# A change to a kernel

A Trainium2 kernel in Tile. Each change is traced through the code before it is run; then its result is given, and at the end why.

## The inputs

From the reference program:

~~~python
D_MODEL = 1024
BATCH = 1
SEQ = 2048
DEPTH = 1
D_MIX = D_MODEL
CONV_CH = D_MIX // 2
CONV_WIDTH = 31
FOX_HEADS = 8
FOX_HEAD_DIM = 64
FOX_WIDTH = FOX_HEADS * FOX_HEAD_DIM
Q_BLOCK = 128
N_MEM = 256
MEM_HEADS = 4
MEM_HEAD_DIM = 128
MEM_INNER = MEM_HEADS * MEM_HEAD_DIM
D_FF = 4 * D_MODEL
EPS = 1e-6
NEG_INF = -1e30
IN_COLS = 2 * CONV_CH + 3 * FOX_WIDTH + FOX_HEADS
kernel_name = "hymba_conformer_fox_sandwich_memory"
_drawn_inputs = setup_inputs
def setup_inputs(seed: int = 0) -> dict:
    key = jax.random.key(seed)
    ks = jax.random.split(key, 24)
    nrm = lambda k, shape, fan_in: jax.random.normal(k, shape, jnp.float32) * (fan_in ** -0.5)
    gain = lambda k, shape: 1.0 + 0.05 * jax.random.normal(k, shape, jnp.float32)
    small = lambda k, shape: 0.02 * jax.random.normal(k, shape, jnp.float32)
    L = DEPTH
    return {
        "x": jax.random.normal(ks[0], (BATCH, SEQ, D_MODEL), jnp.float32),
        "mem": jax.random.normal(ks[1], (BATCH, N_MEM, D_MODEL), jnp.float32),
        "norm_mix_pre": gain(ks[2], (L, D_MODEL)),
        "norm_mix_post": gain(ks[3], (L, D_MODEL)),
        "w_in": nrm(ks[4], (L, D_MODEL, IN_COLS), D_MODEL),
        "b_forget": jax.random.uniform(ks[5], (L, FOX_HEADS), jnp.float32, 1.0, 5.0),
        "conv_w": nrm(ks[6], (L, CONV_WIDTH, CONV_CH), CONV_WIDTH),
        "conv_b": small(ks[7], (L, CONV_CH)),
        "conv_ln_g": gain(ks[8], (L, CONV_CH)),
        "conv_ln_b": small(ks[9], (L, CONV_CH)),
        "w_out": nrm(ks[10], (L, D_MIX, D_MODEL), D_MIX),
        "norm_mem_pre": gain(ks[11], (L, D_MODEL)),
        "norm_mem_post": gain(ks[12], (L, D_MODEL)),
        "norm_memkv": gain(ks[13], (L, D_MODEL)),
        "w_mq": nrm(ks[14], (L, D_MODEL, MEM_INNER), D_MODEL),
        "w_mk": nrm(ks[15], (L, D_MODEL, MEM_INNER), D_MODEL),
        "w_mv": nrm(ks[16], (L, D_MODEL, MEM_INNER), D_MODEL),
        "w_mo": nrm(ks[17], (L, MEM_INNER, D_MODEL), MEM_INNER),
        "norm_mlp_pre": gain(ks[18], (L, D_MODEL)),
        "norm_mlp_post": gain(ks[19], (L, D_MODEL)),
        "w_up": nrm(ks[20], (L, D_MODEL, D_FF), D_MODEL),
        "w_down": nrm(ks[21], (L, D_FF, D_MODEL), D_FF),
    }
def setup_inputs(seed=0):
    import zlib
    import numpy as np
    out = dict(_drawn_inputs(seed))
    spreads = {}
    factors = {'conv_ln_b': 4.148}
    for name, (base, spread) in spreads.items():
        noise = np.random.default_rng([zlib.crc32(name.encode()), seed]).standard_normal(out[name].shape)
        drawn = base * np.exp(spread * noise) if base else spread * noise
        out[name] = __import__('jax').numpy.asarray(drawn.astype(out[name].dtype))
    for name, factor in factors.items():
        out[name] = (out[name] * factor).astype(out[name].dtype)
    return out
~~~

## The kernel

This version passes the check below. Parts that the changes do not touch are left out, as marked.

~~~python
from contextlib import ExitStack, contextmanager
import numpy as np
import concourse.bass as bass
import concourse.tile as tile
from concourse import mybir
from concourse._compat import with_exitstack
from concourse.masks import make_identity
F32 = mybir.dt.float32
F32R = mybir.dt.float32r
AF = mybir.ActivationFunctionType
ALU = mybir.AluOpType
AX = mybir.AxisListType
PSUM = bass.MemoryType.PSUM
DRAM = bass.MemoryType.DRAM
P = 128
S = 2048
D = 1024
KT = D // P
TC = 512
NCH = S // TC
HALF = 1024
NH = 8
DH = 64
CONV = 31
PAD = CONV - 1
CCH = 512
NMEM = 256
MH = 4
DFF = 4096
EPS = 1e-6
NEG = -1e30
# ... lines 32 to 46 stand in the diff
    pinned = False
    def __init__(self, tc, engine):
        self.tc, self.engine = tc, engine
    def __getattr__(self, name):
        op = getattr(self.engine, name)
        def issue(*args, **kw):
            ins = op(*args, **kw)
# ... lines 54 to 57 left out
class Trunk:
    def __init__(self, ctx, tc, ins, out):
# ... lines 60 to 67 left out
        self.sb = pool("sb")
        self.pp = pool("ps", space=PSUM)
        self.dr = pool("dr", space=DRAM)
    def _t(self, pool, shape, dt, tag, bufs, name):
        self.n += 1
        return pool.tile(shape, dt, name=f"{name}_{self.n}", tag=tag, bufs=bufs)
    def tile(self, tag, shape, dt=F32, name="t"):
        return self._t(self.sb, shape, dt, tag, BUFS[tag], name)
    def ps(self, tag, shape=(P, TC)):
        return self._t(self.pp, list(shape), F32, tag, BUFS[tag], tag)
    def st(self, shape, dt=F32, name="st"):
        return self._t(self.sb, shape, dt, "st", 12, name)
    def dram(self, shape, dt=F32, name="d"):
        self.n += 1
        return self.dr.tile(shape, dt, name=f"{name}_{self.n}", tag=f"{name}_{self.n}")
# ... lines 83 to 88 left out
    def load(self, dst, src):
        self.nc.gpsimd.dma_start(dst, src)
    def store(self, dst, src):
        self.nc.sync.dma_start(dst, src)
    def add(self, out, a, b):
        self.v.tensor_tensor(out=out, in0=a, in1=b, op=ALU.add)
    def mul(self, out, a, b):
        self.v.tensor_tensor(out=out, in0=a, in1=b, op=ALU.mult)
    def split(self, hi, lo, x):
        self.a.copy(hi, x)
        self.v.tensor_tensor(out=lo, in0=x, in1=hi.bitcast(F32), op=ALU.subtract)
    def scaled_split(self, hi, lo, x, s):
        self.a.activation(hi, x, AF.Copy, scale=s)
# ... lines 102 to 105 left out
            raw = self.tile("wr", [P] + shape, F32, "wr")
# ... lines 107 to 116 left out
    def mm3(self, ps, lhs, rhs, first=True, last=True):
        mm = self.nc.tensor.matmul
        n = len(lhs)
        for j, ((ah, al), (bh, bl)) in enumerate(zip(lhs, rhs)):
            mm(ps, ah, bh, start=first and j == 0, stop=False)
            mm(ps, ah, bl, start=False, stop=False)
            mm(ps, al, bh, start=False, stop=last and j == n - 1)
# ... lines 124 to 132 left out
        ps = self.ps("stat")
# ... lines 134 to 136 left out
    def token_rstd(self, ss, mean):
        n = ss.shape[1] // P
        r = self.st([P, 4], name="rstd")[:, :n]
        self.a.activation(r, self.token_mean(ss, mean), AF.Sqrt, bias=self.eps, scale=1.0)
        self.v.reciprocal(r, r)
        return r
    def spread(self, r):
        n = r.shape[1]
        ps = self.ps("stat")
        for t in range(n):
            self.nc.tensor.matmul(ps[:, t * P : (t + 1) * P], r[:, t : t + 1].to_broadcast([P, P]), self.ident,
# ... lines 148 to 156 left out
    def setup(self):
        nc, i = self.nc, self.i
        ct = lambda shape, name, dt=F32: self.cpool.tile(shape, dt, name=name)
        self.ident = ct([P, P], "ident")
        make_identity(nc, self.ident)
        self.ones = ct([P, 1], "ones")
        self.v.memset(self.ones, 1.0)
        self.mean_d, self.mean_c = ct([P, 1], "mean_d"), ct([P, 1], "mean_c")
        self.v.memset(self.mean_d, 1.0 / D)
        self.v.memset(self.mean_c, 1.0 / CCH)
        self.eps = ct([P, 1], "eps")
        self.v.memset(self.eps, EPS)
        self.a.activation(self.st([P, 1], name="warm"), self.eps, AF.Sqrt)
        self.g = ct([P, 7, KT], "gains")
        self.cw = ct([P, 4, CONV], "convw")
        self.cvec = ct([P, 3, 4], "cvec")
# ... lines 173 to 186 stand in the diff
        self.d_x1 = [self.dram([P, KT, TC], name="dx1") for _ in range(NCH)]
        self.d_x2 = [self.dram([P, KT, TC], name="dx2") for _ in range(NCH)]
    def setup_late(self):
        nc, i = self.nc, self.i
        self.load(self.cw, i["conv_w"])
        self.load(self.cvec, i["cvec"])
        self.load(self.bf, i["b_forget"])
        z = self.tile("vs", [P, PAD], name="zpad")
# ... lines 195 to 200 stand in the diff
        yield 1
        self.a.copy(self.wf[:, :, 0:NH], raw)
        self.v.tensor_tensor(out=self.wf[:, :, 32 : 32 + NH], in0=raw,
                                in1=self.wf[:, :, 0:NH].bitcast(F32), op=ALU.subtract)
    def mem_load(self):
        m = self.tile("bk", [P, KT, NMEM], name="mem")
        self.load(m, self.i["mem"].rearrange("k p t -> p k t"))
        return m[:, :4], m[:, 4:]
    def x_load(self, c, dma, tag, parts=2):
        xs = [self.tile(tag, [P, 4, TC], name="x") for _ in range(2)]
        n = KT // parts
        for k in range(0, KT, n):
            dma(xs[k // 4][:, k % 4 : k % 4 + n],
                self.i["x"][k : k + n, :, c * TC : (c + 1) * TC].rearrange("k p t -> p k t"))
        return xs
    def normed(self, xs, g, w, stag, out=None, tags=None):
        ss = self.tile(stag, [P, w], name="nss")
        for k in range(KT):
            self.square_sum(ss, xs[k // 4][:, k % 4], k == 0, stag)
# ... lines 220 to 224 left out
        sp = self.halves(out, xs, w, tags) if tags else iter(())
        for k in range(KT):
            x = xs[k // 4][:, k % 4]
            self.v.scalar_tensor_tensor(out=x, in0=x, scalar=g[:, k : k + 1], in1=r,
                                        op0=ALU.mult, op1=ALU.mult)
            if k % 2:
                if k > 1:
                    next(sp, None)
                yield 1.2
        for _ in sp:
            pass
    def halves(self, out, xs, w, tags):
        hl = self.pair8(w, "h", tags)
        out.extend(self.ktiles(hl))
        for k in range(0, KT, 2):
            sl = slice(k % 4, k % 4 + 2)
            self.split(hl[0][k // 4][:, sl], hl[1][k // 4][:, sl], xs[k // 4][:, sl])
            yield 1.2
    def memory(self):
# ... lines 244 to 247 left out
        mk = self.tile("bk", [P, MH, 2, NMEM], F32R, name="mk")
        for h in range(MH):
            w = self.wtiles(i["w_mk"][h], SIDE)
            ps = self.ps("pt")
# ... lines 252 to 255 left out
        mv = self.tile("bk", [P, 2, 2, MH * P], F32R, name="mv")
        pss = [self.ps("sc") for _ in range(2)]
        for q in range(4):
            wh, wl = self.weight(i["w_mv"][q], [2, MH * P], g=SIDE)
            for t in range(2):
                sl = slice(t * P, (t + 1) * P)
# ... lines 262 to 268 left out
    def mix_in(self, h, ht, late, after):
# ... lines 270 to 285 left out
        for b in range(2):
            wv = []
            for q in range(2):
                wv.append([self.tile("mu", [P, 4, 256], F32R, name="wv") for _ in range(2)])
                self.weight(i["w_v"][b, q], [4, 256], wv[q])
            wk = [(wv[k // 4][0][:, k % 4], wv[k // 4][1][:, k % 4]) for k in range(KT)]
            for t in range(8):
                sl = slice((t % 4) * P, (t % 4 + 1) * P)
                ps = self.ps("mm")
                self.mm3(ps[:, :256], [(a[:, sl], bb[:, sl]) for a, bb in ht[t // 4]], wk)
                v = self.tile("ms", [P, 4, 2, DH], F32R, name="v")
                pv = ps[:, :256].rearrange("p (h d) -> p h d", d=DH)
                self.split(v[:, :, 0], v[:, :, 1], pv)
                self.store(
                    self.d_v[h][4 * b : 4 * b + 4, :, t].rearrange("h p d -> p h d"),
                    v.bitcast(F32).rearrange("p h l d -> p h (l d)"))
                yield 2.6
                if b == 1 and t == 3:
                    for _ in after:
                        pass
    def glu(self, h, t, ht):
# ... lines 307 to 311 left out
        for j in range(2):
            ps = self.ps("mm")
            self.mm3(ps, wg, ht[j])
            sig = self.tile("ms", [P, TC], name="sig")
# ... lines 316 to 318 left out
            self.mm3(ps, wa, ht[j])
            self.mul(sig, ps, sig)
            c = 2 * h + j
            self.store(self.d_u[t][:, PAD + c * TC : PAD + (c + 1) * TC], sig)
# ... lines 323 to 326 left out
    def qk(self, h, t, ht, base):
        w = self.wtiles(self.i["w_in"][base + t], SIDE if t == 0 and base == 12 else MAIN)
        for j in range(2):
            ps = self.ps("mm")
            self.mm3(ps, w, ht[j])
            yield 5.1
            o = self.tile("mu", [P, 2, TC], F32R, name="qk")
# ... lines 334 to 340 stand in the diff
        box = {}
        def tap(w):
            cw = self.cw[:, t, w : w + 1]
            if w == 0:
                box["u"] = u = self.tile("vs", [P, PAD + TC], name="cu")
                self.load(u, self.d_u[t][:, c * TC : (c + 1) * TC + PAD])
                box["a"] = a = self.tile("vs", [P, TC], name="acc")
                self.v.tensor_scalar(out=a, in0=u[:, :TC], scalar1=cw, scalar2=self.cvec[:, 0, t : t + 1],
                                     op0=ALU.mult, op1=ALU.add)
            else:
                a = box["a"]
                ins = self.v.scalar_tensor_tensor(out=a, in0=box["u"][:, w : w + TC], scalar=cw, in1=a,
                                                  op0=ALU.mult, op1=ALU.add)
                self.tc.keep_in_program_order(ins)
            if w == CONV - 1:
                self.store(self.d_cu[c][:, t], a)
        for w in range(CONV):
            self.bg.append((c, 0.66, lambda w=w: tap(w)))
    def conv_norm(self, a, tag):
        tot = self.tile(tag, [P, TC], name="tot")
        self.add(tot, a[:, 0], a[:, 1])
        self.add(tot, tot, a[:, 2])
        self.add(tot, tot, a[:, 3])
        yield SCHED["y4"]
        mu = self.ps("stat")
        self.nc.tensor.matmul(mu, self.ones[:, 0:1].to_broadcast([P, P]), tot, start=True, stop=True)
        ss = self.tile(tag, [P, TC], name="lss")
        for t in range(4):
            self.v.scalar_tensor_tensor(out=a[:, t], in0=mu, scalar=-1.0 / CCH, in1=a[:, t],
                                        op0=ALU.mult, op1=ALU.add)
# ... lines 371 to 375 left out
        for t in range(4):
            self.mul(a[:, t], a[:, t], r)
            self.a.activation(a[:, t], a[:, t], AF.Silu, bias=self.cvec[:, 2, t : t + 1],
                              scale=self.cvec[:, 1, t : t + 1])
            yield SCHED["y4"]
    def gate(self, h, ht):
        nc = self.nc
        W = HALF
        z, e, u, ln = [self.tile("mu", [NH, W], name="gate") for _ in range(4)]
        for j in range(2):
            ps = self.ps("mm")
            for k in range(KT):
                xh, xl = ht[j][k]
                nc.tensor.matmul(ps[: 32 + NH], self.wf[:, k], xh, start=k == 0, stop=False)
                nc.tensor.matmul(ps[: 32 + NH], self.wf[:, k], xl, start=False, stop=k == KT - 1)
            sl = slice(j * TC, (j + 1) * TC)
            self.a.copy(e[:, sl], ps[32 : 32 + NH])
            self.v.scalar_tensor_tensor(
                out=z[:, sl], in0=ps[:NH], scalar=self.bf, in1=e[:, sl], op0=ALU.add, op1=ALU.add)
            yield 3.5
        self.a.activation(e, z, AF.Abs)
        self.a.activation(e, e, AF.Exp, scale=-1.0)
        self.v.tensor_scalar(out=u, in0=e, scalar1=1.0, scalar2=None, op0=ALU.add)
        self.v.scalar_tensor_tensor(out=e, in0=u, scalar=-1.0, in1=e, op0=ALU.add, op1=ALU.subtract)
        self.a.activation(ln, u, AF.Ln)
        self.v.reciprocal(u, u)
        self.mul(e, e, u)
        self.v.tensor_tensor(out=ln, in0=ln, in1=e, op=ALU.subtract)
        self.v.tensor_scalar(out=z, in0=z, scalar1=0.0, scalar2=None, op0=ALU.min)
        self.v.tensor_tensor(out=ln, in0=ln, in1=z, op=ALU.subtract)
        self.v.tensor_tensor_scan(
            out=u, data0=self.ones[:NH, 0:1].to_broadcast([NH, W]), data1=ln,
# ... lines 408 to 452 stand in the diff
        nc.tensor.transpose(ps[:32, :P], flat, self.ident)
# ... lines 454 to 537 stand in the diff
    def residual(self, ys, ss, xs, dst):
        r = self.token_rstd(ss, self.mean_d)
        yield 1.5
        r = self.spread(r)
        yield 1
        for k in range(KT):
            y = ys[k // 4][:, k % 4]
            self.mul(y, y, r)
            self.add(y, y, xs[k // 4][:, k % 4])
            if k % 4 == 3:
                self.store(dst[:, k - 3 : k + 1], ys[k // 4])
            yield SCHED["y1"]
    def mix_out(self, c, g):
        nc, i = self.nc, self.i
        cu = self.tile(g["k"], [P, 4, TC], name="cu")
# ... lines 553 to 559 stand in the diff
        yield 1
        yield from self.conv_norm(cu, g["s"])
        hl = self.pair8(TC, "cat", [g["k"]] * 4)
        for b in range(2):
            if b == 1:
                self.mul(at, at, rb)
# ... lines 566 to 572 stand in the diff
            ps = self.ps(g["ps"])
            self.mm3(ps, w, kt)
            self.take_y(ps, ys, f, self.g[:, 1], ss, g["s"])
            yield 5.2
        xs = self.x_load(c, self.load, g["k"])
        yield from self.residual(ys, ss, xs, self.d_x1[c])
        h2 = self.pair8(TC, "h2", [g["k"]] * 4)
        s2 = self.tile(g["s"], [P, TC], name="s2s")
        for k in range(KT):
            x = ys[k // 4][:, k % 4]
            self.scaled_split(h2[0][k // 4][:, k % 4], h2[1][k // 4][:, k % 4], x, self.g[:, 2, k : k + 1])
            self.square_sum(s2, x, k == 0, g["s"])
            yield SCHED["y2"]
        sc = self.token_rstd(s2, self.mean_d)
        self.v.tensor_scalar(out=sc, in0=sc, scalar1=float(P) ** -0.5, scalar2=None, op0=ALU.mult)
        yield from self.cross(c, h2, sc, g)
# ... lines 589 to 595 stand in the diff
            self.mm3(ps, w, kt)
            self.split(q2[f // 2][:, f % 2, 0], q2[f // 2][:, f % 2, 1], ps)
            yield 5.2
        mk = self.tile(g["k"], [P, MH, 2, NMEM], F32R, name="mk2")
        self.load(mk, self.d_mk)
        mv = self.tile(g["k"], [P, 2, 2, MH * P], F32R, name="mv2")
        self.load(mv, self.d_mv)
        o2 = [self.tile(g["k"], [P, 2, 2, TC], F32R, name="mo") for _ in range(2)]
        os = []
        pend = None
        for hd in range(MH + 1):
            if hd < MH:
                q = q2[hd // 2][:, hd % 2]
                p = self.tile(g["u"], [P, 4, NMEM], name="mp")
                rsum = self.st([P, 4], name="rsum")
                for a in range(2):
                    ps = self.ps(g["ps"])
                    for b in range(2):
                        qsl = slice((2 * a + b) * P, (2 * a + b + 1) * P)
                        self.mm3(ps[:, b * NMEM : (b + 1) * NMEM], [(q[:, 0, qsl], q[:, 1, qsl])],
                                 [(mk[:, hd, 0], mk[:, hd, 1])])
                    mx = self.st([P, 2], name="mmx")
                    self.v.tensor_reduce(mx, ps.rearrange("p (b m) -> p b m", b=2), axis=AX.X, op=ALU.max)
                    self.v.scalar_tensor_tensor(out=mx, in0=mx, scalar=-1.0, in1=sc[:, 2 * a : 2 * a + 2],
                                                   op0=ALU.mult, op1=ALU.mult)
                    for b in range(2):
                        t = 2 * a + b
                        self.a.activation(p[:, t], ps[:, b * NMEM : (b + 1) * NMEM], AF.Exp,
                                             bias=mx[:, b : b + 1], scale=sc[:, t : t + 1],
                                             accum_out=rsum[:, t : t + 1])
# ... lines 626 to 631 left out
            if pend is not None:
                pp, ph = pend
                pts = []
                for m in range(2):
                    ps = self.ps(g["tp"])
                    for t in range(4):
                        nc.tensor.transpose(ps[:, t * P : (t + 1) * P], pp[:, t, m * P : (m + 1) * P], self.ident)
                    pt = self.tile(g["u2"], [P, 2, TC], F32R, name="mpt")
                    self.split(pt[:, 0], pt[:, 1], ps)
                    pts.append((pt[:, 0], pt[:, 1]))
                    yield 0.6
                ps = self.ps(g["pv"])
                dsl = slice(ph * P, (ph + 1) * P)
                self.mm3(ps, [(mv[:, m, 0, dsl], mv[:, m, 1, dsl]) for m in range(2)], pts)
                o = o2[ph // 2][:, ph % 2]
                self.split(o[:, 0], o[:, 1], ps)
                os.append((o[:, 0], o[:, 1]))
# ... lines 649 to 655 stand in the diff
            self.load(xs[b], self.d_x1[c][:, 4 * b : 4 * b + 4])
        for f2 in range(4):
            wh, wl = self.weight(i["w_mo"][f2], [2, MH, P], g=g)
            for e in range(2):
                f = 2 * f2 + e
                ps = self.ps(g["ps"])
                self.mm3(ps, [(wh[:, e, k], wl[:, e, k]) for k in range(MH)], os)
                self.take_y(ps, ys, f, self.g[:, 4], ss, g["s"])
                yield 2.6
        yield from self.residual(ys, ss, xs, self.d_x2[c])
        self.x2[c] = ys
    def mlp_prep(self, c):
        nc = self.nc
        xs = self.x2[c]
        hl = self.pair8(TC, "h3", ["mk"] * 4)
        ss = self.tile("ms", [P, TC], name="ss3")
        for k in range(KT):
            x = xs[k // 4][:, k % 4]
            self.scaled_split(hl[0][k // 4][:, k % 4], hl[1][k // 4][:, k % 4], x, self.g[:, 5, k : k + 1])
            self.square_sum(ss, x, k == 0, "ms")
            yield 1.3
        r4 = self.tile("row", [P, 4], name="r2")
        self.v.tensor_scalar(out=r4, in0=self.token_mean(ss, self.mean_d), scalar1=EPS, scalar2=None, op0=ALU.add)
        self.v.reciprocal(r4, r4)
        self.h3[c] = (self.ktiles(hl), r4)
        self.kept = self.x2.pop(c)
    def mlp(self, c, before=(), ahead=()):
        nc, i = self.nc, self.i
        before, ahead = iter(before), iter(ahead)
        ht, r4 = self.h3.pop(c)
        ys = [self.tile("mk", [P, 4, TC], name="yacc") for _ in range(2)]
        ssy = r2 = None
        def up(f):
            hid = self.tile("mu", [P, 2, TC], F32R, name="hid")
            w = self.wtiles(i["w_up"][f])
            ps = self.ps("mm")
            self.mm3(ps, w, ht)
            r = self.tile("ms", [P, TC], name="relu")
            self.a.activation(r, ps, AF.Relu)
            self.a.activation(r, r, AF.Square)
            self.split(hid[:, 0], hid[:, 1], r)
# ... lines 697 to 699 left out
        for f in range(5):
            hids.append(up(f))
            next(before, None)
            next(before, None)
            yield 5.2
        for _ in before:
            pass
        for blk in range(nb):
            cur, hids = hids[:4], hids[4:]
            if blk == nb - 1 and c == NCH - 1:
                yield from self.finale(c, cur, ys, r4)
                return
            if blk == nb - 1:
                r2 = self.tile("ms", [P, TC], name="r2b")
                self.a.copy(r2, self.spread(r4))
                ssy = self.tile("ms", [P, TC], name="ssy")
            for o2 in range(4):
                wh, wl = self.weight(i["w_down"][blk, o2], [2, 4, P])
                for e in range(2):
                    o = 2 * o2 + e
                    ps = self.ps("mm")
                    self.mm3(ps, [(wh[:, e, k], wl[:, e, k]) for k in range(4)], cur)
                    y = ys[o // 4][:, o % 4]
                    if blk == 0:
                        self.a.copy(y, ps)
                    else:
                        self.add(y, ps, y)
                    if blk == nb - 1:
                        self.mul(y, y, r2)
                        self.square_sum(ssy, y, o == 0, "ms")
                if blk == nb - 1:
                    for _ in range(3):
                        next(ahead, None)
                yield 5.2
            for f in range(4 * blk + 5, min(4 * blk + 9, DFF // P)):
                hids.append(up(f))
                yield 5.2
        for _ in ahead:
            pass
        self.fin[c] = (ys, ssy)
    def finale(self, c, cur, ys, r4):
        ws = []
        for o2 in range(4):
            w = self.tile("bk", [P, 2, 2, 4, P], F32R, name="wlast")
            ws.append(self.weight(self.i["w_down"][DFF // 512 - 1, o2], [2, 4, P], (w[:, 0], w[:, 1])))
        r2 = self.tile("ms", [P, TC], name="r2b")
        self.a.copy(r2, self.spread(r4))
        def out(sl, ssy):
            r = self.spread(self.token_rstd(ssy, self.mean_d))
            yield
            for f in range(KT):
                y = ys[f // 4][:, f % 4, sl]
                self.v.scalar_tensor_tensor(out=y, in0=y, scalar=self.g[:, 6, f : f + 1], in1=r,
                                            op0=ALU.mult, op1=ALU.mult)
                self.add(y, y, self.kept[f // 4][:, f % 4, sl])
                if f % 2:
                    dst = self.out[f - 1 : f + 1, :, c * TC + sl.start : c * TC + sl.stop]
                    self.store(dst.rearrange("k p t -> p k t"), ys[f // 4][:, f % 4 - 1 : f % 4 + 1, sl])
                yield
        prior = iter(())
        for b in range(TC // QB):
            sl = slice(b * QB, (b + 1) * QB)
            ssy = self.tile("ms", [P, QB], name="ssy")
            for o in range(KT):
                wh, wl = ws[o // 2]
                ps = self.ps("mm")[:, :QB]
                self.mm3(ps, [(wh[:, o % 2, k], wl[:, o % 2, k]) for k in range(4)],
                         [(h[:, sl], l[:, sl]) for h, l in cur])
                y = ys[o // 4][:, o % 4, sl]
                self.add(y, ps, y)
                self.mul(y, y, r2[:, sl])
                self.square_sum(ssy, y, o == 0, "ms")
                next(prior, None)
                yield 2.6
            for _ in prior:
                pass
            prior = out(sl, ssy)
        for _ in prior:
            pass
    def mlp_out(self, c):
        nc = self.nc
        ys, ssy = self.fin.pop(c)
        r = self.spread(self.token_rstd(ssy, self.mean_d))
        yield 1
        xs = []
        def fetch(f):
            xs.append(self.tile("ms", [P, TC], name="x2r"))
            self.load(xs[f], self.d_x2[c][:, f])
        fetch(0)
        for f in range(KT):
            if f + 1 < KT:
                fetch(f + 1)
            y = ys[f // 4][:, f % 4]
            self.v.scalar_tensor_tensor(out=y, in0=y, scalar=self.g[:, 6, f : f + 1], in1=r,
                                           op0=ALU.mult, op1=ALU.mult)
            self.add(y, y, xs[f])
# ... lines 796 to 803 left out
    def background(self, t):
        while self.bg and self.tb < t:
            _, cost, fn = self.bg.pop(0)
# ... lines 807 to 839 left out
    def run(self):
# ... lines 841 to 844 left out
        xs = self.x_load(0, nc.sync.dma_start, "mk", 4)
        nc.sync.dma_start(self.g, self.i["gains"])
        h = [[] for _ in range(NCH)]
        tags = ["mk"] * 4, ["mk", "mk", "bk", "bk"]
        n0 = self.normed(xs, self.g[:, 0], TC, "ms", h[0], tags[0])
        xs = [xs] + [None] * 3
        def norm(c, *to):
            xs[c] = self.x_load(c, nc.sync.dma_start if c == 1 else self.load, "bk")
            yield 1
            yield from self.normed(xs[c], self.g[:, 0], TC, "ms" if c == 1 else "bs", *to)
        def side():
            yield from self.memory()
            yield from norm(2)
            yield from norm(3)
        def halves(c):
            yield from self.halves(h[c], xs[c], TC, tags[c % 2])
        Engine.pinned = True
        late = self.setup_late()
        next(late)
        next(n0)
        n1 = norm(1, h[1], tags[1])
        m0 = self.mix_in(0, h[:2], n1, halves(2))
        next(m0)
        next(n0)
        next(n0)
        next(n0)
        next(m0)
        next(n1)
        self.drive(n0)
        self.drive(late)
        next(n1)
        for _ in range(4):
            next(m0)
        Engine.pinned = False
        self.drive(m0, side(), ratio=SCHED["r0"], bg=SCHED["a0"])
        done = set()
        def tail():
            for c in range(NCH):
                yield from self.attend(c)
# ... lines 884 to 890 stand in the diff
            while c not in done:
                next(side, None)
            yield from self.mlp_prep(c)
        m1 = self.mix_in(1, h[2:], halves(3), prep(0))
        self.drive(m1, side, ratio=SCHED["a1"], bg=SCHED["b1"], drain=False)
        self.drive(self.mlp(0, (), prep(1)), side, ratio=SCHED["m0"], bg=SCHED["bm"], drain=False)
        self.drive(self.mlp(1, self.mlp_out(0), prep(2)), side, ratio=SCHED["m1"], bg=SCHED["bm"], drain=False)
# ... lines 898 to 900 left out
def trunk_kernel(ctx: ExitStack, tc: tile.TileContext, *args):
    ins = dict(zip(_NAMES, args))
# ... lines 903 to 905 left out
def _layout(a):
# ... lines 907 to 910 left out
    def vec(v):
        return v.reshape(-1, P).T
    L = {}
    L["x"] = f["x"].T.reshape(KT, P, S)
    L["mem"] = f["mem"].T.reshape(KT, P, NMEM)
    L["gains"] = np.stack([vec(f[n]) for n in (
        "norm_mix_pre", "norm_mix_post", "norm_mem_pre", "norm_memkv", "norm_mem_post",
        "norm_mlp_pre", "norm_mlp_post")], axis=1)
    w = f["w_in"]
    L["w_in"] = cols(w[:, :2048])
    L["w_v"] = w[:, 2048:2560].reshape(2, 4, P, 2, 256).transpose(3, 0, 2, 1, 4)
    L["w_f"] = w[:, 2560:].reshape(KT, P, NH).transpose(1, 0, 2)
    L["b_forget"] = f["b_forget"].reshape(NH, 1)
    L["conv_w"] = f["conv_w"].reshape(CONV, 4, P).transpose(2, 1, 0)
    L["cvec"] = np.stack([vec(f[n]) for n in ("conv_b", "conv_ln_g", "conv_ln_b")], axis=1)
    L["w_out"] = cols(f["w_out"])
    L["w_mq"] = cols(f["w_mq"])
    L["w_mk"] = cols(f["w_mk"])
# ... lines 929 to 933 left out
def kernel(**inputs):
# ... lines 935 to 938 left out
    for name, a in _layout(inputs).items():
        arrays[f"in_{name}_dram"] = a
        args.append(nc.dram_tensor(f"in_{name}_dram", a.shape, mybir.dt.from_np(a.dtype), kind="ExternalInput").ap())
    args.append(nc.dram_tensor("out_0_dram", (KT, P, S), F32, kind="ExternalOutput").ap())
# ... lines 943 to 947 left out
~~~

## The check

Each version is built for the chip and then run in the instruction-level simulator with its race detector on. The run must end, and the outputs must be finite and agree with the reference within bounds. A version can fail by a data race, a semaphore race, a deadlock, NaN or inf, wrong values, a read of memory that it has not written, or a refusal by the build. The simulator fills memory that was never written with NaN and refuses most reads of bytes that still belong to an earlier tile. Tile gives a tile its slot at its first write; tiles of one tag take their slots in the order in which the code first writes them, while other ready work may be reordered; a deadlock over slots is found when the kernel is built.

## Change 1, to the kernel above

~~~diff
--- before.py
+++ after.py
@@ -32,15 +32,14 @@
 QB = 256
 BUFS = {
     "wr": 2, "wh": 2, "wl": 2, "xh": 1, "xl": 1,
-    "mk": 6, "bk": 7, "vk": 1,
+    "mk": 6, "bk": 7,
     "mu": 5, "bu": 2, "bp": 2,
-    "ms": 4, "bs": 3, "vs": 4,
+    "ms": 4, "bs": 3, "bq": 2, "ba": 2, "vs": 3,
     "row": 2,
     "mm": 2, "sc": 2, "pt": 2, "o": 1, "stat": 1,
 }
 MAIN = dict(k="mk", u="mu", u2="mu", s="ms", ps="mm", tp="mm", pv="mm", w=("wh", "wl"))
 SIDE = dict(k="bk", u="bu", u2="bp", s="bs", ps="sc", tp="pt", pv="o", w=("xh", "xl"))
-FIRST = dict(SIDE, rb="vk", y1="vk", q1="vk")
 SCHED = dict(hw=135, hb=117, hs=62.8, hm=39.2, r0=0.243, a0=0.35, a1=1.16, b1=0.186, m0=0.85, m1=0.986, m2=1.12,
            bm=0.161, y1=3.05, y2=2.3, y3=2.97, y4=1.95)
 class Engine:
@@ -173,14 +172,19 @@
         self.bf = ct([NH, 1], "bf")
         self.wf = ct([P, KT, 32 + NH], "wf", F32R)
         self.carry = ct([NH, 1], "carry")
+        self.mask = ct([P, TC], "mask")
+        nc.gpsimd.memset(self.mask, 0.0)
+        nc.gpsimd.affine_select(out=self.mask[:, TC - P :], in_=self.mask[:, TC - P :], pattern=[[-1, P]],
+                                compare_op=ALU.is_ge, fill=NEG, base=0, channel_multiplier=1)
         self.rs = {c: ct([P, NH, 4], f"rs{c}") for c in range(NCH)}
         self.d_u = [self.dram([P, PAD + S], name="du") for _ in range(4)]
         self.d_cu = [self.dram([P, 4, TC], name="dcu") for _ in range(NCH)]
         self.d_att = [self.dram([4, P, TC], name="datt") for _ in range(NCH)]
         self.d_k = [[self.dram([2, 2, DH, HALF], name="dk") for _ in range(2)] for _ in range(4)]
-        self.d_q = [[self.dram([2, 2, DH, TC], name="dq") for _ in range(NCH)] for _ in range(4)]
+        self.d_q = [[self.dram([2, 2, DH + 2, TC], name="dq") for _ in range(NCH)] for _ in range(4)]
+        self.d_kx = [self.dram([NH, 3, HALF], name="dkx") for _ in range(2)]
+        self.d_m = [[self.dram([4, P], name="dm") for _ in range(NH)] for _ in range(NCH)]
         self.d_v = [self.dram([NH, P, 8, P], name="dv") for _ in range(2)]
-        self.d_nc = [self.dram([NH, HALF], name="dnc") for _ in range(2)]
         self.d_rs = [self.dram([NH, TC], name="drs") for _ in range(NCH)]
         self.d_mk = self.dram([P, MH, 2, NMEM], name="dmk")
         self.d_mv = self.dram([P, 2, 2, MH * P], name="dmv")
@@ -195,6 +199,14 @@
         self.v.memset(z, 0.0)
         for t in range(4):
             self.store(self.d_u[t][:, :PAD], z)
+        one = self.tile("mu", [NH, 2 * TC], name="one")
+        self.v.memset(one, 1.0)
+        for h in range(2):
+            self.load(self.d_kx[h][:, 2], one[:, :HALF])
+        for t in range(4):
+            for c in range(NCH):
+                self.load(self.d_q[t][c][:, :, DH:].rearrange("e l o t -> (e l) o t"),
+                          one[:4].rearrange("p (o t) -> p o t", o=2))
         self.v.memset(self.wf.bitcast(F32), 0.0)
         raw = self.tile("vs", [P, KT, NH], name="wfraw")
         self.load(raw, i["w_f"])
@@ -334,7 +346,7 @@
             self.scaled_split(o[:, 0], o[:, 1], ps, 1.0 if base == 12 else DH ** -0.5)
             for e in range(2):
                 dst = (self.d_k[t][h][e, :, :, j * TC : (j + 1) * TC] if base == 12
-                       else self.d_q[t][2 * h + j][e])
+                       else self.d_q[t][2 * h + j][e, :, :DH])
                 self.store(dst.rearrange("l d t -> d l t"), o[e * DH : (e + 1) * DH].bitcast(F32))
             yield 0.1
     def conv_push(self, c, t):
@@ -408,45 +420,30 @@
             initial=0.0 if h == 0 else self.carry, op0=ALU.mult, op1=ALU.add)
         if h == 0:
             self.a.copy(self.carry, u[:, W - 1 : W])
-        self.store(self.d_nc[h], u)
+        self.split(e.bitcast(F32R), z.bitcast(F32R), u)
+        self.store(self.d_kx[h][:, 0], e)
+        self.store(self.d_kx[h][:, 1], z)
     def attend(self, c):
         nc = self.nc
-        L = TC * (c + 1)
-        small = L <= HALF
-        pend = None
+        peaks, sums = [], []
         for hd in range(NH):
-            t, e = hd // 2, hd % 2
-            if small:
-                kv = self.tile("bk", [P, 2, L], F32R, name="kv")
-                ks, v = kv[:, 0], kv[:, 1].rearrange("p (t d) -> p t d", d=P)
-            else:
-                ks = self.tile("bk", [P, L], F32R, name="ks")
-                v = self.tile("bk", [P, L // P, P], F32R, name="vv")
-            bias = self.tile("vk" if hd % 2 else "bk", [P, L], name="bias")
-            for g in range((L + HALF - 1) // HALF):
-                w = min(HALF, L - g * HALF)
-                sl = slice(g * HALF, g * HALF + w)
-                self.load(ks[:, sl], self.d_k[t][g][e, :, :, :w].rearrange("l d t -> (l d) t"))
-                self.load(bias[:, sl], self.d_nc[g][hd : hd + 1, :w].to_broadcast([P, w]))
-                self.load(v[:, 8 * g : 8 * g + w // P], self.d_v[g][hd, :, : w // P])
-            q = self.tile("bu", [P, 2, TC], F32R, name="q")
-            for r in range(2):
-                self.load(q[r * DH : (r + 1) * DH], self.d_q[t][c][e].rearrange("l d t -> d l t"))
-            for b in range(TC // QB):
-                rows = []
-                sc = self.scores(c, hd, b, ks, bias, q, small, rows)
-                pv = self.values(*pend) if pend is not None else iter(())
-                for cost in sc:
-                    yield cost
-                    cost = next(sc, None)
-                    if cost is not None:
-                        yield cost
-                    cost = next(pv, None)
-                    if cost is not None:
-                        yield cost
-                yield from pv
-                pend = (c, hd, b, rows, v)
-        yield from self.values(*pend)
+            T = {}
+            peaks.append(self.peaks(c, hd, T))
+            sums.append(self.values(c, hd, T))
+        n = 4 * (c + 1)
+        def chain(gens):
+            for g in gens:
+                yield from g
+        p1, p2 = chain(peaks), chain(sums)
+        for _ in range(n + 4):
+            cost = next(p1, None)
+            if cost is not None:
+                yield cost
+        for cost in p2:
+            yield cost
+            cost = next(p1, None)
+            if cost is not None:
+                yield cost
         flat = self.rs[c].rearrange("p a b -> p (a b)")
         self.v.reciprocal(flat, flat)
         ps = self.ps("stat")
@@ -454,84 +451,99 @@
         rt = self.tile("bs", [32, P], name="rt")
         self.a.copy(rt, ps[:32, :P])
         self.store(self.d_rs[c].rearrange("a (b c) -> (a b) c", c=P), rt)
-    def scores(self, c, hd, b, ks, bias, q, small, rows):
+    def halves_of(self, L):
+        for g in range((L + HALF - 1) // HALF):
+            w = min(HALF, L - g * HALF)
+            yield g, w, slice(g * HALF, g * HALF + w)
+    def peaks(self, c, hd, T):
         nc = self.nc
-        L = c * TC + (b + 1) * QB
-        dg = self.tile("bs", [P, 2, P], name="dg")
-        nc.gpsimd.affine_select(
-            out=dg, in_=bias[:, L - QB : L].rearrange("p (t k) -> p t k", k=P), pattern=[[0, 2], [-1, P]],
-            compare_op=ALU.is_ge, fill=NEG, base=0, channel_multiplier=1)
-        if small:
-            pr = self.tile("bk", [P, 2, HALF], name="prow")
-            rows += [pr[:, 0, :L], pr[:, 1, :L]]
-        else:
-            rows += [self.tile("bk", [P, L], name="prow") for _ in range(2)]
-        mx = self.st([P, 2, 8], name="mx")
-        for t in range(2):
-            Lt = L - (1 - t) * P
-            p = rows[t][:, :Lt]
-            qs = slice(b * QB + t * P, b * QB + (t + 1) * P)
-            n = 0
-            for k0 in range(0, Lt, TC):
+        t, e = hd // 2, hd % 2
+        L = TC * (c + 1)
+        T["kb"] = kb = self.tile("bk", [P, L], F32R, name="kb")
+        for g, w, sl in self.halves_of(L):
+            self.load(kb[:DH, sl], self.d_k[t][g][e, 0, :, :w])
+            self.load(kb[DH : DH + 3, sl], self.d_kx[g][hd, :, :w])
+        q1 = self.tile("bq", [P, TC], F32R, name="q1")
+        self.load(q1[: DH + 2], self.d_q[t][c][e, 0])
+        mx = self.st([P, 4, 4], name="mx")
+        for t4 in range(4):
+            Lt = c * TC + (t4 + 1) * P
+            for n, k0 in enumerate(range(0, Lt, TC)):
                 w = min(TC, Lt - k0)
                 ps = self.ps("sc")
-                nc.tensor.matmul(ps[:, :w], q[:, 0, qs], ks[:, k0 : k0 + w], start=True, stop=False)
-                nc.tensor.matmul(ps[:, :w], q[:, 1, qs], ks[:, k0 : k0 + w], start=False, stop=True)
-                d0 = max(Lt - P, k0)
-                parts = []
-                if min(d0, k0 + w) > k0:
-                    parts.append((k0, min(d0, k0 + w), bias[:, k0 : min(d0, k0 + w)]))
+                nc.tensor.matmul(ps[:, :w], q1[: DH + 2, t4 * P : (t4 + 1) * P], kb[: DH + 2, k0 : k0 + w],
+                                 start=True, stop=True)
                 if k0 + w == Lt:
-                    parts.append((d0, Lt, dg[:, t]))
-                for (a, z, bi) in parts:
                     self.v.tensor_tensor_reduce(
-                        out=p[:, a:z], in0=ps[:, a - k0 : z - k0], in1=bi, op0=ALU.add, op1=ALU.max,
-                        scale=1.0, scalar=-3e38, accum_out=mx[:, t, n : n + 1])
-                    n += 1
-                if k0 + w == Lt:
-                    nm = mx[:, t, 7:8]
-                    self.v.tensor_reduce(nm, mx[:, t, :n], axis=AX.X, op=ALU.max, negate=True)
-                    self.a.activation(p, p, AF.Exp, bias=nm, scale=1.0,
-                                         accum_out=self.rs[c][:, hd, 2 * b + t : 2 * b + t + 1])
-                yield 0.43 * w / TC
-    def values(self, c, hd, b, prow, v):
+                        out=ps[:, :w], in0=ps[:, :w], in1=self.mask[:, TC - w :], op0=ALU.add, op1=ALU.max,
+                        scale=1.0, scalar=-3e38, accum_out=mx[:, t4, n : n + 1])
+                else:
+                    self.v.tensor_reduce(mx[:, t4, n : n + 1], ps, axis=AX.X, op=ALU.max)
+                yield 0.23 * w / TC
+            if t4 == 1:
+                T["ka"] = ka = self.tile("bk", [P, L], F32R, name="ka")
+                T["v"] = v = self.tile("bk", [P, L // P, P], F32R, name="vv")
+                T["q"] = q = self.tile("bu", [P, 2, TC], F32R, name="q")
+                for g, w, sl in self.halves_of(L):
+                    self.load(ka[:, sl], self.d_k[t][g][e, :, :, :w].rearrange("l d t -> (l d) t"))
+                    self.load(v[:, 8 * g : 8 * g + w // P], self.d_v[g][hd, :, : w // P])
+                for r in range(2):
+                    self.load(q[r * DH : (r + 1) * DH, 0], self.d_q[t][c][e, 0, :DH])
+                self.load(q[: DH + 2, 1], self.d_q[t][c][e, 1])
+        nm = self.st([P, 4], name="nm")
+        self.v.tensor_reduce(nm, mx[:, :, : c + 1], axis=AX.X, op=ALU.max, negate=True)
+        ps = self.ps("stat")
+        nc.tensor.transpose(ps[:4, :P], nm, self.ident)
+        mr = self.tile("row", [4, P], F32R, name="mr")
+        self.a.copy(mr, ps[:4, :P])
+        self.store(self.d_m[c][hd], mr.bitcast(F32))
+        self.load(T["q"][DH + 2 : DH + 3, 1], self.d_m[c][hd].rearrange("a b -> (a b)")[None])
+    def values(self, c, hd, T):
         nc = self.nc
-        L = c * TC + (b + 1) * QB
         e = hd % 2
-        nk = L // P
-        o = self.ps("o")[:, :QB]
+        ka, kb, v, q = T["ka"], T["kb"], T["v"], T["q"]
+        nk = 4 * (c + 1)
+        o = self.ps("o")
+        acc = None
         prev = None
-        for k0 in range(0, nk + 2, 2):
+        for j in range(nk + 1):
             cur = None
-            if k0 < nk:
-                pt, at = self.ps("pt"), 0
-                for k in range(2):
-                    for t in range(1 if k0 + k == nk - 1 else 0, 2):
-                        nc.tensor.transpose(
-                            pt[:, at : at + P], prow[t][:, (k0 + k) * P : (k0 + k + 1) * P], self.ident)
-                        at += P
+            if j < nk:
+                q0 = max(j - 4 * c, 0) * P
+                js = slice(j * P, (j + 1) * P)
+                ps = self.ps("pt")
+                nc.tensor.matmul(ps[:, q0:], ka[:, js], q[:, 0, q0:], start=True, stop=False)
+                nc.tensor.matmul(ps[:, q0:], kb[: DH + 3, js], q[: DH + 3, 1, q0:], start=False, stop=True)
+                p = self.tile("ba" if j == 0 else "bs", [P, TC], name="p")
+                self.a.activation(p[:, q0:], ps[:, q0:], AF.Exp)
+                if j >= 4 * c:
+                    dg = p[:, q0 : q0 + P]
+                    nc.gpsimd.affine_select(out=dg, in_=dg, pattern=[[1, P]], compare_op=ALU.is_ge, fill=0.0,
+                                            base=0, channel_multiplier=-1)
                 pp = self.tile("bp", [P, 2, TC], F32R, name="pp")
-                self.split(pp[:, 0, :at], pp[:, 1, :at], pt[:, :at])
-                cur = (k0, pp)
+                self.split(pp[:, 0, q0:], pp[:, 1, q0:], p[:, q0:])
+                if j == 0:
+                    acc = p
+                else:
+                    nc.gpsimd.tensor_tensor(out=acc[:, q0:], in0=acc[:, q0:], in1=p[:, q0:], op=ALU.add)
+                cur = (j, q0, pp)
             if prev is not None:
-                g, pp = prev
-                order = [(0, 0), (0, 1), (1, 0), (1, 1)]
-                if g == nk - 2:
-                    order = [(0, 0), (1, 0), (1, 1), (0, 1)] if g == 0 else order[2:] + order[:2]
-                for n, (k, l) in enumerate(order):
-                    if g + k == nk - 1:
-                        out, rhs = o[:, P:], pp[:, l, QB : QB + P]
-                    else:
-                        out, rhs = o, pp[:, l, k * QB : (k + 1) * QB]
-                    nc.tensor.matmul(out, v[:, g + k], rhs, start=g == 0 and n == 0, stop=g == nk - 2 and n == 3)
+                k, z, pp = prev
+                for l in range(2):
+                    nc.tensor.matmul(o[:, z:], v[:, k], pp[:, l, z:], start=k == 0 and l == 0,
+                                     stop=k == nk - 1 and l == 1)
             prev = cur
-            if k0 % 4 == 0 or k0 >= nk:
-                yield 1.74 if 0 < k0 < nk else 0.87
-        tmp = self.tile("bs", [P, QB], name="otmp")
+            if j < nk:
+                yield 0.9 * (TC - q0) / TC
+        ps = self.ps("stat")
+        for t in range(4):
+            nc.tensor.matmul(ps[:, t : t + 1], acc[:, t * P : (t + 1) * P], self.ones, start=True, stop=True)
+        self.a.copy(self.rs[c][:, hd], ps[:, :4])
+        tmp = self.tile("bs", [P, TC], name="otmp")
         mine, other = slice(e * DH, (e + 1) * DH), slice((1 - e) * DH, (2 - e) * DH)
         self.a.copy(tmp[mine], o[other])
         self.add(tmp[mine], o[mine], tmp[mine])
-        self.store(self.d_att[c][hd // 2, mine, b * QB : (b + 1) * QB], tmp[mine])
+        self.store(self.d_att[c][hd // 2, mine], tmp[mine])
     def take_y(self, ps, ys, f, g, ss, tag):
         self.a.activation(ys[f // 4][:, f % 4], ps, AF.Copy, scale=g[:, f : f + 1])
         self.square_sum(ss, ps, f == 0, tag)
@@ -553,7 +565,7 @@
         self.load(cu, self.d_cu[c])
         at = self.tile(g["k"], [P, 4, TC], name="at")
         self.load(at, self.d_att[c].rearrange("t p n -> p t n"))
-        rb = self.tile(g.get("rb", g["k"]), [P, 4, TC], name="rb")
+        rb = self.tile(g["k"], [P, 4, TC], name="rb")
         for e in range(2):
             self.load(rb[e * DH : (e + 1) * DH],
                       self.d_rs[c].rearrange("(t e) n -> e t n", e=2)[e : e + 1].to_broadcast([DH, 4, TC]))
@@ -566,7 +578,7 @@
             self.split(hl[0][b], hl[1][b], (cu, at)[b])
             yield SCHED["y3"]
         kt = self.ktiles(hl)
-        ys = [self.tile(t, [P, 4, TC], name="y") for t in (g["k"], g.get("y1", g["k"]))]
+        ys = [self.tile(t, [P, 4, TC], name="y") for t in (g["k"], g["k"])]
         ss = self.tile(g["s"], [P, TC], name="ss")
         for f in range(KT):
             w = self.wtiles(i["w_out"][f], g)
@@ -589,7 +601,7 @@
     def cross(self, c, h2, sc, g):
         nc, i = self.nc, self.i
         kt = self.ktiles(h2)
-        q2 = [self.tile(t, [P, 2, 2, TC], F32R, name="mq") for t in (g["k"], g.get("q1", g["k"]))]
+        q2 = [self.tile(t, [P, 2, 2, TC], F32R, name="mq") for t in (g["k"], g["k"])]
         for f in range(MH):
             w = self.wtiles(i["w_mq"][f], g)
             ps = self.ps(g["ps"])
@@ -649,7 +661,7 @@
                 yield 1.5
             if hd < MH:
                 pend = (p, hd)
-        ys = [self.tile(t, [P, 4, TC], name="y2") for t in (g["k"], g.get("y1", g["k"]))]
+        ys = [self.tile(t, [P, 4, TC], name="y2") for t in (g["k"], g["k"])]
         ss = self.tile(g["s"], [P, TC], name="ss2")
         xs = [self.tile(g["k"], [P, 4, TC], name="x1") for _ in range(2)]
         for b in range(2):
@@ -884,7 +896,7 @@
                 while self.x2:
                     yield None
                 self.conv_flush(c)
-                yield from self.mix_out(c, FIRST if c == 0 else SIDE)
+                yield from self.mix_out(c, SIDE)
                 done.add(c)
         side = tail()
         def prep(c):
~~~

### Trace

1. The hunks, in order.
- BUFS: tag `vk` (1 slot) goes; `bk` stays at 7; `bq` 2 and `ba` 2 are new; `vs` goes from 4 to 3. `FIRST` goes.
- Setup: const `mask` [128,512]; `d_q` grows to DH+2 = 66 rows; `d_kx` replaces `d_nc`; `d_m` is new.
- setup_late: tile `one` on `mu`, stored as ones into `d_kx` row 2 and `d_q` rows 64 and 65.
- qk: the store goes to `[e, :, :DH]`.
- gate: `u` is split into `e` and `z`, then stored to `d_kx` rows 0 and 1.
- attend, peaks, values: new attention with tags `bk`, `bq`, `bu`, `ba`, `bs`, `bp`, `row` and PSUM `sc`, `pt`, `o`, `stat`.
- mix_out and cross: `rb`, `y1` and `q1` move from `vk` to `g["k"]`. tail passes SIDE for c = 0 too.

2. Space. Out: `vk` 8192 bytes (a [P,4,TC] tile) and one `vs` slot, 542*4 = 2168, padded to 2176, together 10368. In: `bq` 2*2048, `ba` 2*2048, `mask` 2048, together 10240. `row` may grow from 32 to 512 bytes per slot, at most 960 more. `mx` [P,4,4] is 64 bytes, the same as the old [P,2,8]. `one` is 4096 bytes, the size of a `mu` slot. Growth is under 1 KiB and the full total cannot be formed, so the sum is skipped.

3. Operand rows of the score matmul. `q1[:66]` holds 64 rows of q hi and two rows of ones. `kb[:66]` holds k hi and the hi and lo parts of the cumulative gate. Every byte has a writer: `d_kx` rows 0 and 1 in gate, row 2 in setup_late, `d_q` rows 64:66 in setup_late and rows :64 in qk. In values, `kb[:67]` meets `q[:67, 1]`: rows 0..63 are q lo from `d_q[...][e, 1]`, rows 64 and 65 are ones, and row 66 is the negated max loaded from `d_m`. `ka` is [k hi; k lo] against q hi held twice. The sum is qh*kh + qh*kl + ql*kh + gate - max, as wanted. All operands start at partition 0, with K = 66, 67 or 128.

4. Mask. For c = 0, t4 = 0: Lt = 128, w = 128, and `mask[:, 384:]` is the triangle. For t4 = 3: w = 512, the whole mask, with the triangle in its last 128 columns. For c = 3, t4 = 1: Lt = 1792, k0 = 0, 512, 1024 take `tensor_reduce`, and k0 = 1536 with w = 256 takes `mask[:, 256:]`. mx has n up to 3 and `mx[:, :, : c + 1]` is fully written. One operand is PSUM and one SBUF, with an fp32 PSUM output, which the Trainium skill's PSUM page allows for VectorE.

5. Can exp overflow before the triangle is cleared? Future keys inside one 128-block add at most 127 steps of gate. With b_forget at 1 that is roughly 0.35 each, about 45, so exp stays finite. `affine_select` with pattern [[1,P]] and multiplier -1 keeps q >= k and fills 0.0. Pool touches only the SBUF tiles `p` and `acc`. The `o` accumulation starts at j = 0 over the full width, and later blocks accumulate over q0 onward. This closes.

6. Slots of `bk`: who else holds them? `tags = ["mk"] * 4, ["mk", "mk", "bk", "bk"]` and `halves(c)` uses `tags[c % 2]`, so h[3] occupies two `mk` and two `bk` slots from halves(3) in m1 onward. m1 is `mix_in(1, h[2:], halves(3), prep(0))`. Its last reads of h[3] are the V matmuls with `ht[t // 4]` at t = 4..7 of b = 1. While they are outstanding, 7 - 2 = 5 `bk` slots are left.

7. Does mix_out(0) lie before those reads? In mix_in: `if b == 1 and t == 3: for _ in after: pass`. `after` is prep(0), which runs `while c not in done: next(side, None)` and then mlp_prep(0). So all of attend(0), mix_out(0) and mlp_prep(0) is issued before t = 4.

8. Attention at c = 0 with 5 slots. The lead is n + 4 = 8 trips of p1, two heads. kb0, ka0, v0, kb1, ka1 fill five, and v1 waits for head 0. values(0) needs only head 0's tiles and `pt`, `o`, `ba`, `bs`, `bp`, none of them queued behind v1. Head 0 ends and releases three. No cycle here.

9. mix_out(0) under SIDE, counting `bk`. cu, at, rb: 3. b = 0 writes cat hi0 and lo0: 5. cu is dead after its split, so hi1 takes its slot; rb is dead after `self.mul(at, at, rb)`, so lo1 takes that. Live now: at, hi0, lo0, hi1, lo1 = 5. at dies after its split and y0 (f = 0) takes its place: 5 live. At f = 4, take_y writes `ys[1]`, a sixth tile, while all four cat tiles are still read by `mm3(ps, w, kt)` for f = 4..7. Six are needed and five are free. Before the change y1 sat in `vk`, and the count was exactly 5.

10. Same count in cross: the four h2 tiles stay live while `q2` is written, q0 at f = 0 and q1 at f = 2, so 6 again; `q1` in `vk` had kept it at 5.

11. Can the scheduler escape by running t = 4..7 of m1 first, freeing h[3]? Those trips need `mm` PSUM (2 slots) and `v = self.tile("ms", ...)`. mlp_prep(0), earlier in code, first writes `ss = self.tile("ms", ..., name="ss3")`, and tiles of one tag are first written in code order. ss3 needs `self.x2[0]`, the result of mix_out(0). So v(t=4) waits for ss3, ss3 for mix_out(0), and mix_out(0) for the `bk` slot of y1. The matmuls of t = 4 and t = 5 can fill both `mm` slots, but t = 6 needs one released by the split into v(t=4). Thus t = 7 never runs and h[3] keeps its two `bk` slots. The circle is closed: y1 slot -> h[3] release -> t = 6, 7 -> v(t=4) -> ss3 -> x2[0] -> y1.

12. Could xs[3] or others leave more room? xs[3] is dead after halves(3) and already counted as free. mk and mv of memory go out to DRAM (`d_mk`, `d_mv`) and are reloaded. No slot beyond 7 exists, so nothing helps.

13. Remaining places. `vs` at 3: each conv tile pair is u and acc, and two slots suffice for one pair to progress. `ba` 2 holds acc of one head plus the next. `stat` 1 is used by closed groups, each copied out directly. `row` mr is stored and reloaded through `d_m`, a tracked DRAM tile. None of these forms a cycle.

14. Weighing: the numeric path of the new attention holds up on the printed lines. The slot count of steps 9 to 11 is independent of timing and is met when the build allocates slots, before any simulation. The forecast is a deadlock over `bk` slots, found at build in mix_out(0) at y1. The remaining doubt is in the unseen lines of pair8 and mix_in.

Verdict before the run: it deadlocks (chance of passing: 13 in 100).

### Result

The version deadlocked.

~~~text
DeadlockException: Deadlock detected!
Tile q1_976_5830 (needed by I-5831, InstDMACopy from kernel.py::89) is waiting for a slot of tag 'bq' of pool 'sb' (bufs=2); all of that tag's slots are held by q1_916_5611, q1_933_5657.
Tile acc_718_4121 (needed by I-4122, InstTensorScalarPtr from kernel.py::52) is waiting for a slot of tag 'vs' of pool 'sb' (bufs=3); all of that tag's slots are held by acc_628_3424, cu_627_3422, cu_717_4119.
Tile y_647_3543 (needed by I-3852, InstActivation from kernel.py::52) is waiting for a slot of tag 'bk' of pool 'sb' (bufs=7); all of that tag's slots are held by cat_636_3502, cat_637_3503, cat_638_3504, cat_639_3505, h_511_2916, h_512_2917, y_646_3542.
Tile xh_701_3993 (needed by I-3995, InstTensorCopy from kernel.py::52) is waiting for a slot of tag 'xh' of pool 'sb' (bufs=1); all of that tag's slots are held by xh_692_3923.
Tile sc_694_3927 (needed by I-3928, InstMatmult from kernel.py::120) is waiting for a slot of tag 'sc' of pool 'ps' (bufs=2); all of that tag's slots are held by sc_683_3827, sc_689_3892.
Tile wr_760_4462 (needed by I-4463, InstDMACopy from kernel.py::106) is waiting for a slot of tag 'wr' of pool 'sb' (bufs=2); all of that tag's slots are held by wr_700_3991, wr_756_4429.
If the tiles on a line above must be live at the same time, raise bufs= for their tag or give some of them another tag.
  line 955, in kernel: with tile.TileContext(nc) as tc:
~~~

## Trying a fix

Step 9 found it: y_647 is `ys[1]` of mix_out(0); the seven `bk` slots hold cat_636 to cat_639, y_646, and h_511, h_512 of h[3]. Step 10's `q1` and the later `y2` repeat the sixth tile. An 8192-byte slot can return without adding space.

~~~diff
--- before.py
+++ after.py
@@ -35,5 +35,5 @@
     "mk": 6, "bk": 7,
     "mu": 5, "bu": 2, "bp": 2,
-    "ms": 4, "bs": 3, "bq": 2, "ba": 2, "vs": 3,
+    "ms": 4, "bs": 3, "vk": 1, "vs": 3,
     "row": 2,
     "mm": 2, "sc": 2, "pt": 2, "o": 1, "stat": 1,
@@ -41,4 +41,5 @@
 MAIN = dict(k="mk", u="mu", u2="mu", s="ms", ps="mm", tp="mm", pv="mm", w=("wh", "wl"))
 SIDE = dict(k="bk", u="bu", u2="bp", s="bs", ps="sc", tp="pt", pv="o", w=("xh", "xl"))
+FIRST = dict(SIDE, y1="vk", q1="vk")
 SCHED = dict(hw=135, hb=117, hs=62.8, hm=39.2, r0=0.243, a0=0.35, a1=1.16, b1=0.186, m0=0.85, m1=0.986, m2=1.12,
            bm=0.161, y1=3.05, y2=2.3, y3=2.97, y4=1.95)
@@ -427,6 +428,7 @@
         nc = self.nc
         peaks, sums = [], []
+        shared = self.tile("vk", [P, 4, TC], name="qacc")
         for hd in range(NH):
-            T = {}
+            T = {"s": shared}
             peaks.append(self.peaks(c, hd, T))
             sums.append(self.values(c, hd, T))
@@ -464,5 +466,5 @@
             self.load(kb[:DH, sl], self.d_k[t][g][e, 0, :, :w])
             self.load(kb[DH : DH + 3, sl], self.d_kx[g][hd, :, :w])
-        q1 = self.tile("bq", [P, TC], F32R, name="q1")
+        q1 = T["s"][:, e].bitcast(F32R)
         self.load(q1[: DH + 2], self.d_q[t][c][e, 0])
         mx = self.st([P, 4, 4], name="mx")
@@ -515,5 +517,5 @@
                 nc.tensor.matmul(ps[:, q0:], ka[:, js], q[:, 0, q0:], start=True, stop=False)
                 nc.tensor.matmul(ps[:, q0:], kb[: DH + 3, js], q[: DH + 3, 1, q0:], start=False, stop=True)
-                p = self.tile("ba" if j == 0 else "bs", [P, TC], name="p")
+                p = T["s"][:, 2 + e] if j == 0 else self.tile("bs", [P, TC], name="p")
                 self.a.activation(p[:, q0:], ps[:, q0:], AF.Exp)
                 if j >= 4 * c:
@@ -579,5 +581,5 @@
             yield SCHED["y3"]
         kt = self.ktiles(hl)
-        ys = [self.tile(t, [P, 4, TC], name="y") for t in (g["k"], g["k"])]
+        ys = [self.tile(t, [P, 4, TC], name="y") for t in (g["k"], g.get("y1", g["k"]))]
         ss = self.tile(g["s"], [P, TC], name="ss")
         for f in range(KT):
@@ -602,5 +604,5 @@
         nc, i = self.nc, self.i
         kt = self.ktiles(h2)
-        q2 = [self.tile(t, [P, 2, 2, TC], F32R, name="mq") for t in (g["k"], g["k"])]
+        q2 = [self.tile(t, [P, 2, 2, TC], F32R, name="mq") for t in (g["k"], g.get("q1", g["k"]))]
         for f in range(MH):
             w = self.wtiles(i["w_mq"][f], g)
@@ -662,5 +664,5 @@
             if hd < MH:
                 pend = (p, hd)
-        ys = [self.tile(t, [P, 4, TC], name="y2") for t in (g["k"], g["k"])]
+        ys = [self.tile(t, [P, 4, TC], name="y2") for t in (g["k"], g.get("y1", g["k"]))]
         ss = self.tile(g["s"], [P, TC], name="ss2")
         xs = [self.tile(g["k"], [P, 4, TC], name="x1") for _ in range(2)]
@@ -897,5 +899,5 @@
                     yield None
                 self.conv_flush(c)
-                yield from self.mix_out(c, SIDE)
+                yield from self.mix_out(c, FIRST if c == 0 else SIDE)
                 done.add(c)
         side = tail()
~~~

The two `bq` and two `ba` slots, 8192 bytes together, become one `vk` tile whose four quarters serve both head parities; mix_out(0) reuses it, so `bk` peaks at five there. Space is unchanged. The main risks are attend(1) waiting in `vk` for mlp_prep(0) to read `y2`, with `stat` order in between, and hidden faults. Those reads come before mlp_prep's own `stat`, so no cycle is seen. Chance of passing: 66 in 100.

The patched version was refused by the build.

~~~text
DOES NOT COMPILE: [INTERNAL_ERROR] [NCC_INLA001] Unhandled exception with message: === BIR verification failed ===
Reason: Instruction output is consumed by FP32r matmult I-2438 but is not rounded to FP32r
Instruction: I-2528
Opcode: Activation
Instruction Source: (Activation: I-2528)Source Kernel "kernel:"File "kernel.py",line 53
Output index: 0
Argument AP:
Access Pattern: [[2048,128],[1,512]]
Offset: 1024
Memory Location: {qacc_370_2431}@SB<0,219616>(128x8192)#Internal DebugInfo: <qacc_370_2431||[128, 4, 512]>
[cut]
~~~

### A second try, on top of the first

The deadlock is gone and the first cause held; the patch fell short by mixing number formats in one location. The build refuses I-2528, an Activation writing qacc at offset 1024, quarter 2: that is `self.a.activation(p[:, q0:], ...)` at j = 0, an F32 sum. Matmul I-2438 reads an F32R quarter of the same tile, `q1`, so every write to it must be rounded. The sums must stay F32, so they need another location at no added space. The two 4096-byte `bu` slots can hold one F32R tile for `q1` and one F32 tile for the sums, while `vk` holds only the F32R `q` of both parities. Reusing a region obeys code order: at c = 0 the `q` load at `t4 == 1` of head hd + 2 precedes the last read in values of head hd, so the load moves behind the loop.

~~~diff
--- before.py
+++ after.py
@@ -428,7 +428,10 @@
         nc = self.nc
         peaks, sums = [], []
-        shared = self.tile("vk", [P, 4, TC], name="qacc")
+        qs = self.tile("vk", [P, 4, TC], F32R, name="q")
+        q1s = self.tile("bu", [P, 2, TC], F32R, name="q1")
+        accs = self.tile("bu", [P, 2, TC], name="acc")
         for hd in range(NH):
-            T = {"s": shared}
+            e = hd % 2
+            T = {"q": qs[:, 2 * e : 2 * e + 2], "q1": q1s[:, e], "acc": accs[:, e]}
             peaks.append(self.peaks(c, hd, T))
             sums.append(self.values(c, hd, T))
@@ -466,5 +469,5 @@
             self.load(kb[:DH, sl], self.d_k[t][g][e, 0, :, :w])
             self.load(kb[DH : DH + 3, sl], self.d_kx[g][hd, :, :w])
-        q1 = T["s"][:, e].bitcast(F32R)
+        q, q1 = T["q"], T["q1"]
         self.load(q1[: DH + 2], self.d_q[t][c][e, 0])
         mx = self.st([P, 4, 4], name="mx")
@@ -486,11 +489,10 @@
                 T["ka"] = ka = self.tile("bk", [P, L], F32R, name="ka")
                 T["v"] = v = self.tile("bk", [P, L // P, P], F32R, name="vv")
-                T["q"] = q = self.tile("bu", [P, 2, TC], F32R, name="q")
                 for g, w, sl in self.halves_of(L):
                     self.load(ka[:, sl], self.d_k[t][g][e, :, :, :w].rearrange("l d t -> (l d) t"))
                     self.load(v[:, 8 * g : 8 * g + w // P], self.d_v[g][hd, :, : w // P])
-                for r in range(2):
-                    self.load(q[r * DH : (r + 1) * DH, 0], self.d_q[t][c][e, 0, :DH])
-                self.load(q[: DH + 2, 1], self.d_q[t][c][e, 1])
+        for r in range(2):
+            self.load(q[r * DH : (r + 1) * DH, 0], self.d_q[t][c][e, 0, :DH])
+        self.load(q[: DH + 2, 1], self.d_q[t][c][e, 1])
         nm = self.st([P, 4], name="nm")
         self.v.tensor_reduce(nm, mx[:, :, : c + 1], axis=AX.X, op=ALU.max, negate=True)
@@ -517,5 +519,5 @@
                 nc.tensor.matmul(ps[:, q0:], ka[:, js], q[:, 0, q0:], start=True, stop=False)
                 nc.tensor.matmul(ps[:, q0:], kb[: DH + 3, js], q[: DH + 3, 1, q0:], start=False, stop=True)
-                p = T["s"][:, 2 + e] if j == 0 else self.tile("bs", [P, TC], name="p")
+                p = T["acc"] if j == 0 else self.tile("bs", [P, TC], name="p")
                 self.a.activation(p[:, q0:], ps[:, q0:], AF.Exp)
                 if j >= 4 * c:
~~~

F32 sums and F32R operands no longer share a location, and the tags keep their sizes. In code, p1 is 2n + 3 calls along when values of head 0 issues its last `q` reads; head 2 now loads `q` at call 3n + 1, at least 13, later than those reads. Remaining risks are a hidden fault in the new attention, numeric or in `d_kx`, and slot order in attend(1). Chance of passing: 70 in 100.

The patched version passed the check.

The run confirms that the slot and format faults are both gone; the patched version was not run on a chip. The patch cures the deadlock. That `h_511` and `h_512` belong to h[3] rests partly on left-out lines. The patch gives up the removal of `vk` and the early `q` load, and makes attend(1)'s `q` loads wait for mlp_prep(0)'s reads of `y2`. No run tested the `y1`, `q1` and `y2` hunks alone. The second try's "every write to it must be rounded" is too wide: `self.v.memset(self.wf.bitcast(F32), 0.0)` writes a tile that FP32r matmuls read in `gate`, and that kernel passes.

## Why change 1 failed

A tile needs a slot at its first write, and one is freed only by the last use of an earlier tile of that tag. If the last use of every tile that holds one of the tag's slots waits for the new tile, no order helps. In the first kernel, `y1="vk"` and `q1="vk"` gave the sixth live tile a home outside `bk`.

The build sets a second rule: an Activation whose output an FP32r matmul consumes must round it to FP32r. As the refusal shows, it matches the two by the whole location, not by quarters.

On a chip. The build stops while the instructions are being ordered, so no program exists and nothing reaches a chip.

The trace in hindsight. The forecast was right. Step 9 decided it, with step 11 giving a circle read from the code. The message prints no wait on `ms` or `mm`. It prints a nearer chain: `sc_694`, `xh_701` and `wr_760` wait for slots, and `wr_700` of mix_out(0) holds one of the two `wr` slots, which m1's weights share. Which code needs `wr_760` is not printed. Step 8 is false in "needs only": `values` also writes `stat`, but its reads of `kb`, `ka` and `v` come before that, so the release of the three slots stands. Step 13 is false in "each copied out directly": in conv_norm, `mu = self.ps("stat")` is read in place by four `scalar_tensor_tensor` calls. Its finding of no cycle stands for `vs` and `stat`, since the patched version keeps `vs` at 3 and `stat` at 1.

Step 10 names a second shortage, at `q2`; the patched version moves that tile to `vk`. The trace missed a third: at `y2`, two `mo`, two `x1` and two `y2` tiles make 6 against 5 (not run alone). Step 5's 0.35 per step was an estimate. The doubt over pair8 is settled by the four `cat` holders.

To carry over. When a change sends a tile from its own tag back to a shared one, count the tiles live at its first write, including those another interleaved generator holds, and check whether their last readers wait, through data or through the order of first writes in a tag, for the work that needs the slot.
